# A change to a kernel

A Trainium2 kernel in raw Bass. Each change is traced through the code before it is run; then its result is given, and at the end why.

## The inputs

From the reference program:

~~~python
D_MODEL = 1024
BATCH = 1
SEQ = 256
DEPTH = 2
N_A = DEPTH // 2
N_B = DEPTH - N_A
POOL_WINDOWS = (2, 4, 8, 16)
POOL_GROUPS = len(POOL_WINDOWS)
GC = D_MODEL // POOL_GROUPS
N_HEADS = 16
HEAD_DIM = D_MODEL // N_HEADS
D_FF = 4 * D_MODEL
Q_BLOCK = 128
EPS = 1e-6
DEPTH_2 = 1
D_MIX = D_MODEL
D_CONV = D_MIX // 2
D_ATTN = D_MIX - D_CONV
CONV_WIDTH = 3
CONV_GROUPS = 8
HEAD_DIM_2 = 64
V_DIM = 2 * HEAD_DIM_2
N_HEADS_2 = D_ATTN // V_DIM
Q_WIDTH = N_HEADS_2 * 2 * HEAD_DIM_2
D_IN = 3 * D_CONV + 2 * Q_WIDTH + N_HEADS_2 * V_DIM
N_EXPERT_GROUPS = 4
EXPERTS_PER_GROUP = 8
TOP_K = 2
D_EXPERT = D_MODEL // 2
_drawn_inputs = setup_inputs
def setup_inputs(seed=0):
    out = dict(first_inputs(seed))
    for name, value in second_inputs(seed + 1).items():
        if name != "x":
            out[name + "_2"] = value
    return out
def setup_inputs(seed=0):
    import zlib
    import numpy as np
    out = dict(_drawn_inputs(seed))
    spreads = {}
    factors = {'attn_norm_g_2': 3.504,
     'conv_out_g_2': 12.953,
     'q_norm_g_2': 7.354,
     'k_norm_g_2': 8.0,
     'lambda_q1_2': 6.329,
     'lambda_k1_2': 5.414,
     'lambda_q2_2': 4.479,
     'lambda_k2_2': 8.0,
     'attn_subln_g_2': 8.0,
     'ffn_norm_g_2': 4.293}
    for name, (base, spread) in spreads.items():
        noise = np.random.default_rng([zlib.crc32(name.encode()), seed]).standard_normal(out[name].shape)
        drawn = base * np.exp(spread * noise) if base else spread * noise
        out[name] = __import__('jax').numpy.asarray(drawn.astype(out[name].dtype))
    for name, factor in factors.items():
        out[name] = (out[name] * factor).astype(out[name].dtype)
    return out
~~~

## The kernel

This version passes the check below. Parts that the changes do not touch are left out, as marked.

~~~python
from contextlib import ExitStack
import concourse.bass as bass
import numpy as np
from concourse import mybir
P = 128
D = 1024
T = 256
TT = T // P
KD = D // P
FF = 4096
COLS = 512
EPS = 1e-6
NEG = -1e30
HEADS, DH = 16, 64
# ... lines 15 to 20 left out
BATCH = P // SLOTS
GROUPS = NG * NE // BATCH
PASSES = T // SLOTS
RING = 4
# ... lines 25 to 32 left out
C_IDENT, C_NTRI, C_NONE, C_STRICT, C_CAUSAL, C_BEFORE, C_ONES, C_BLOCK, C_IOTA, C_RANK, C_END = (
# ... lines 34 to 36 left out
    row, col = i[:, None], i[None, :]
# ... lines 38 to 55 left out
S_GAINS, S_POOLG, S_QKG, S_CONVW, S_CONVG, S_SUBG, S_LAM, S_ROUTER, SMALL_END = (
# ... lines 57 to 72 left out
N_MLP = (1, 25)
N_KV = 17
N_WO = 23
N_IN = 41
N_WOUT = 47
N_MOE = 49
ROW_CHUNKS = {N_KV + 4, N_KV + 5, N_WO, N_WO + 1, N_IN + 2, N_WOUT, N_WOUT + 1}
PAIRS = RING // 2
# ... lines 81 to 86 stand in the diff
UNITS = TT * HEADS2
UNIT_STEP = {GATED + 3 * (u // 2) + u % 2: u for u in range(UNITS)}
# ... lines 89 to 108 left out
def build(nc, a, out):
    ctx = ExitStack()
    with ctx:
        def sem(name):
            return ctx.enter_context(nc.semaphore(name))
# ... lines 114 to 120 left out
        def sb(name, shape, dt=F32):
            return at(name, shape, region(4 * int(np.prod(shape[1:]))), dt)
        K = 1024
# ... lines 124 to 129 left out
        gains = packed[:, S_GAINS:S_POOLG].rearrange("p (g k) -> p g k", k=KD)
# ... lines 131 to 136 left out
        wr = packed[:, S_ROUTER:SMALL_END].rearrange("p (k e) -> p k e", k=KD)
        row = sb("row", [P, D])
# ... lines 139 to 150 stand in the diff
        small = sb("small", [P, 320])
        posm = sb("posm", [P, TT, NG * NE])
        comb = sb("comb", [P, TT, NG * NE])
# ... lines 154 to 158 left out
        w_hi = at("w_hi", [P, 4, 1024], w_base, F32R)
        w_lo = at("w_lo", [P, 4, 1024], w_base + 16 * K, F32R)
        mixT_hi = at("mixT_hi", [P, KD, T], w_base + 32 * K, F32R)
        mixT_lo = at("mixT_lo", [P, KD, T], w_base + 40 * K, F32R)
        hT_hi = at("hT_hi", [P, KD, T], w_base + 48 * K, F32R)
        hT_lo = at("hT_lo", [P, KD, T], w_base + 56 * K, F32R)
# ... lines 165 to 170 left out
        aT_hi = at("aT_hi", [P, 4, T], kqv + 8 * K, F32R)
        aT_lo = at("aT_lo", [P, 4, T], kqv + 12 * K, F32R)
        rT = at("rT", [P, 4, T], kqv + 16 * K)
        aT = at("aT", [P, 4, T], kqv + 20 * K)
        scratch = region(20 * K + 64)
        mg = at("mg", [P, TT, D], scratch)
# ... lines 177 to 186 left out
        ps = ctx.enter_context(nc.psum_tensor("ps", [P, 8, COLS], F32))
        acc = ps[:, 0:4, :].rearrange("p (t b) c -> p t (b c)", t=TT)
        def wk(b):
            return ps[:, 4 + b, :]
        ident = consts[:, C_IDENT:C_IDENT + P]
# ... lines 192 to 195 left out
        before = consts[:, C_BEFORE:C_BEFORE + P]
        ones = consts[:, C_ONES:C_ONES + P]
# ... lines 198 to 201 left out
        kT = kbuf[:, :].rearrange("p (k t) -> p k t", k=KD)
        qT = qbuf[:, :].rearrange("p (k t) -> p k t", k=KD)
# ... lines 204 to 214 left out
        o2 = h[:, :, 0:COLS]
        a2 = h[:, 0, COLS:D].rearrange("p (b t) -> p b t", b=2)
# ... lines 217 to 222 stand in the diff
        act_r = moe[:, 768:1280]
        act_s = moe[:, 1280:1792]
# ... lines 225 to 236 left out
        lo_ready = sem("lo_ready")
        quarters_used = sem("quarters_used")
        chunks_used = sem("chunks_used")
        row_loaded = sem("row_loaded")
        q_hi = sem("q_hi")
        q_lo = sem("q_lo")
# ... lines 243 to 252 left out
        dve_order = sem("dve_order")
        pe_order = sem("pe_order")
        x_ready = sem("x_ready")
# ... lines 256 to 261 stand in the diff
        hT_lo_ready = sem("hT_lo_ready")
        m_ready = sem("m_ready")
# ... lines 264 to 266 left out
        mg_ready = sem("mg_ready")
        r2_ready = sem("r2_ready")
        scaled = sem("scaled")
        relu_ready = sem("relu_ready")
        sq_hi = sem("sq_hi")
        sq_full = sem("sq_full")
        sq_ready = sem("sq_ready")
        proj_done = sem("proj_done")
        proj_taken = sem("proj_taken")
        v_taken = sem("v_taken")
# ... lines 277 to 283 left out
        oT_ready = sem("oT_ready")
# ... lines 285 to 347 left out
        def quarter(n, f):
            if n in ROW_CHUNKS:
                return slot(n)[:, 1024 * f:1024 * (f + 1)].rearrange("p (k w) -> p k w", k=KD)
            return slot(n).rearrange("p (k w) -> p k w", k=KD)[:, :, f * P:(f + 1) * P]
        def mlp_quarter(n, j, f):
            if j % 2:
                return slot(n)[:, 1024 * f:1024 * (f + 1)].rearrange("p (k w) -> p k w", k=KD)
            return slot(n).rearrange("p (k w) -> p k w", k=KD)[:, :, f * P:(f + 1) * P]
        def ahead_of(n, f):
            return n + (f + AHEAD) // 4, (f + AHEAD) % 4
# ... lines 358 to 477 left out
        def _(pe):
            mm = nc.tensor.matmul
            def mm3(out, lhs, rhs, start, stop, **kw):
                (a_hi, a_lo), (b_hi, b_lo) = lhs, rhs
                mm(out, a_hi, b_hi, start=start, stop=False, skip_group_check=True)
                mm(out, a_hi, b_lo, start=False, stop=False, skip_group_check=True)
                return mm(out, a_lo, b_hi, start=False, stop=stop, skip_group_check=True)
            def arrived(n):
                pe.wait_ge(slot_loaded[n % RING], 16 * (n // RING + 1))
            def split(n, f, i=0):
                pe.wait_ge(lo_ready, i * QI + (4 * (n - 1) + f + 1))
            def transposes(src, ready, count):
                for s in range(TT):
                    pe.wait_ge(ready, count - 1 + s)
                    for k in range(KD):
                        c = (k % 2) * T + s * P
# ... lines 494 to 504 stand in the diff
                for kk in range(2):
                    k = 2 * f + kk
                    for s in range(TT):
# ... lines 508 to 515 stand in the diff
                for k in (2 * b, 2 * b + 1):
                    for s in range(TT):
                        last = mm(wk(b)[:, (k % 2) * T + s * P:(k % 2) * T + T], h[:, s, k * P:(k + 1) * P],
# ... lines 519 to 524 left out
            for s in range(TT):
                for g in range(4):
                    for c in range(2):
                        last = mm(acc[:, s, 256 * g:256 * g + 256], yT[:, 2 * g + c, s * P:(s + 1) * P], pw[:, 2 * g + c, :],
                                  start=(c == 0), stop=(c == 1))
# ... lines 530 to 578 stand in the diff
                r, m = 64 * (i % 2), i // 2
                z = zbank(i)
                mm(z[:, 0:T], kT[r:r + 64, m, 0:P], qT[r:r + 64, m, :], start=True, stop=False, skip_group_check=True)
# ... lines 582 to 604 left out
            pe.wait_ge(v_taken, 4)
            for i in range(HEADS + 3):
# ... lines 607 to 610 left out
                if 2 <= i < HEADS + 2:
# ... lines 612 to 635 stand in the diff
                    mm(ps[:, 4, :], blockmean, sq2[:, 0:COLS], start=True, stop=True)
                    mm(ps[:, 5, :], blockmean, sq2[:, COLS:D], start=True, stop=True).then_inc(ms2_done, 1)
                elif i == 1:
                    pe.wait_ge(ms2_ready, 1)
                    mm(ps[:, 4, :], blockmean, sq2[:, 0:COLS], start=True, stop=True)
                    mm(ps[:, 5, :], blockmean, sq2[:, COLS:D], start=True, stop=True).then_inc(ms2_done, 1)
# ... lines 642 to 676 left out
            def turn_output(s):
                pe.wait_ge(o2n_ready, s + 1)
                pe.wait_ge(conv_gated, 4) if s == 0 else pe.wait_ge(ms2_ready, 6)
                for hd in range(4):
                    last = nc.tensor.transpose(ps[:, 4 + s, hd * P:(hd + 1) * P], o2[:, s, hd * VD:(hd + 1) * VD], ident)
                last.then_inc(o2T_done, 1)
# ... lines 683 to 698 stand in the diff
                    token_major([ps[:, 6 + s, :] for s in range(TT)], p - 8)
                elif p < OUT:
# ... lines 701 to 809 left out
        def _(act):
            order = Order(act, act_order)
            fn = nc.scalar.activation
            turns = [0]
            def sum_squares(src, s, scale=1.0):
                fn(h[:, s, :], src, ACT.Square, scale=scale, accum_out=ss[:, s:s + 1]).then_inc(ss_ready, 1)
            def rsqrt():
                act.wait_ge(ms_ready, turns[0] + 1)
                order(fn(lnv[:, :], ms[:, :], ACT.Ln))
                fn(r0[:, :], lnv[:, :], ACT.Exp, scale=-0.5).then_inc(r0_ready, 1)
                turns[0] += 1
            def pre_norm(x_count):
                for s in range(TT):
# ... lines 823 to 843 stand in the diff
                act.wait_ge(quarters_used, i * QI + (4 * n + f - 3))
                fn(w_hi[:, f, :].rearrange("p (k w) -> p k w", k=KD), src, ACT.Copy).then_inc(hi_ready, 1)
            def ahead(n, f):
                n, f = ahead_of(n, f)
                if n < N_MOE:
                    split(n, f, quarter(n, f))
            def ahead_step(p):
                p += AHEAD
                if p < STEPS:
                    n, f = step_quarter(p)
                    if f == 0:
                        act.wait_ge(slot_loaded[n % RING], 16 * (n // RING + 1))
                    act.wait_ge(quarters_used, 4 * N_IN + p - 3)
                    fn(w_hi[:, p % 4, :].rearrange("p (k w) -> p k w", k=KD), quarter(n, f), ACT.Copy).then_inc(hi_ready, 1)
# ... lines 858 to 867 left out
            for s in range(TT):
                act.wait_ge(scaled, s + 1)
                sum_squares(mg[:, s, :], s)
            rsqrt()
# ... lines 872 to 906 stand in the diff
            for i in range(HEADS + 4):
                if i < HEADS:
                    act.wait_ge(absz_ready, i + 1)
                    order(fn(att[:, 1, i % 3, :], att[:, 0, i % 3, :], ACT.Exp))
                    fn(att[:, 1, i % 3, :], att[:, 1, i % 3, :], ACT.Ln, bias=1.0).then_inc(log_ready, 1)
                if 2 <= i < HEADS + 2:
                    act.wait_ge(arg_done, i - 1)
                    fn(att[:, 3, (i - 2) % 3, :], ps[:, (i - 2) % 6, 0:384], ACT.Exp).then_inc(prob_ready, 1)
                if i >= 4 and i % 2 == 0:
                    m = (i - 4) // 2
# ... lines 917 to 928 stand in the diff
                return buf if i < 2 else buf[:, (i - 2) * T:(i - 1) * T]
            def wide_rsqrt(i):
                act.wait_ge(ms2_done, i + 1)
                src = ps[:, 4:6, :].rearrange("p b c -> p (b c)") if i < 2 else ps[:, 5, 0:T]
                fn(part(wms, i), src, ACT.Copy, bias=EPS).then_inc(ms2_ready, 1)
# ... lines 934 to 936 left out
            def squares(i):
                act.wait_ge(quarters_used, 4 * (N_IN + 1 + i))
                src = ps[:, 2 * i:2 * i + 2, :].rearrange("p b c -> p (b c)")
# ... lines 940 to 951 left out
            for p in range(STEPS):
                if p in UNIT_STEP:
# ... lines 954 to 956 left out
                    for c in range(2):
                        fn(e2[:, u % 2, c, 0:nk], ps[:, c, 0:nk], ACT.Exp, bias=st2[:, u % 2, c:c + 1],
                           accum_out=st2[:, u % 2, 2 + c:3 + c]).then_inc(e2_ready, 1)
                if p - 2 in UNIT_STEP:
# ... lines 961 to 963 left out
                    fn(a2T[:, u % 2, 0:nk], ps[:, 2, 0:nk], ACT.Copy).then_inc(a2T_ready, 1)
                if p == OUT + 1:
# ... lines 966 to 972 stand in the diff
                    act.wait_ge(quarters_used, 4 * N_IN + GATED)
                    for s in range(TT):
                        fn(v2[:, s, :], ps[:, 6 + s, :], ACT.Copy).then_inc(v2_ready, 1)
                if GATED < p <= OUT:
                    r, f = (p - 1 - GATED) % 3, (p - 1 - GATED) // 3
                    if r == 0:
                        act.wait_ge(quarters_used, 4 * N_IN + p)
# ... lines 980 to 1035 left out
        def _(dve):
# ... lines 1037 to 1040 left out
            def rsqrt():
                i = turns[0]
                dve.wait_ge(ss_ready, 2 * i + 2)
                ve.tensor_scalar(ms[:, :], ss[:, :], 1.0 / D, EPS, ALU.mult, ALU.add).then_inc(ms_ready, 1)
                dve.wait_ge(r0_ready, i + 1)
                order(ve.tensor_tensor(r1[:, :], r0[:, :], r0[:, :], ALU.mult))
                order(ve.scalar_tensor_tensor(r1[:, :], r1[:, :], -0.5, ms[:, :], ALU.mult, ALU.mult))
                order(ve.scalar_tensor_tensor(rstd[:, :], r1[:, :], 1.5, r0[:, :], ALU.add, ALU.mult))
                turns[0] += 1
            def normalise():
                rsqrt()
                for s in range(TT):
                    ve.tensor_scalar(h[:, s, :], x[:, s, :], rstd[:, s:s + 1], None, ALU.mult).then_inc(h_ready, 1)
            def add_to_x():
                rsqrt()
                for s in range(TT):
                    ve.scalar_tensor_tensor(x[:, s, :], mg[:, s, :], rstd[:, s:s + 1], x[:, s, :], ALU.mult, ALU.add)\
# ... lines 1058 to 1084 stand in the diff
                                 w_hi[:, f, :].rearrange("p (k w) -> p k w", k=KD).bitcast(F32), ALU.subtract).then_inc(lo_ready, 1)
            def ahead(n, f):
                n, f = ahead_of(n, f)
                if n < N_MOE:
                    split(n, f, quarter(n, f))
            def ahead_step(p):
                p += AHEAD
                if p < STEPS:
                    n, f = step_quarter(p)
                    dve.wait_ge(hi_ready, 4 * (N_IN - 1) + p + 1)
                    ve.tensor_tensor(w_lo[:, p % 4, :].rearrange("p (k w) -> p k w", k=KD), quarter(n, f),
                                     w_hi[:, p % 4, :].rearrange("p (k w) -> p k w", k=KD).bitcast(F32), ALU.subtract)\
                      .then_inc(lo_ready, 1)
# ... lines 1098 to 1109 left out
            for s in range(TT):
                dve.wait_ge(quarters_used, 2 * s + 2)
                ve.tensor_tensor(mg[:, s, :], acc[:, s, :], scale_row[:, :], ALU.mult).then_inc(scaled, 1)
            for s in range(TT):
                dve.wait_ge(ss_ready, 2 * turns[0] + s + 1)
# ... lines 1115 to 1151 stand in the diff
                    order(ve.tensor_scalar(att[:, 2, i % 3, :], ps[:, i % 6, 0:384], 0.0, None, ALU.max))
                    ve.scalar_tensor_tensor(att[:, 0, i % 3, :], att[:, 2, i % 3, :], -2.0, ps[:, i % 6, 0:384],
                                            ALU.mult, ALU.add).then_inc(absz_ready, 1)
                if 1 <= i <= HEADS:
                    dve.wait_ge(log_ready, i)
                    ve.tensor_tensor(att[:, 2, (i - 1) % 3, :], att[:, 2, (i - 1) % 3, :], att[:, 1, (i - 1) % 3, :],
                                     ALU.add).then_inc(lp_ready, 1)
                if i >= 4 and i % 2 == 0:
                    m = (i - 4) // 2
                    dve.wait_ge(oT_hi, m + 1)
# ... lines 1162 to 1173 stand in the diff
            order(ve.tensor_scalar(qg8[:, :], qkg[:, 0:1], DH ** -0.5, None, ALU.mult))
            order(ve.tensor_scalar(subg[:, :], subg[:, :], 1.0 - LAM_INIT, None, ALU.mult))
# ... lines 1176 to 1228 left out
            for p in range(STEPS):
                if p in UNIT_STEP:
                    u = UNIT_STEP[p]
                    dve.wait_ge(s2_done, u + 1)
                    ve.tensor_reduce(st2[:, u % 2, 0:2], ps[:, 0:2, 0:(u // 4 + 1) * P], AX.X, ALU.max,
# ... lines 1234 to 1240 stand in the diff
                    conv_input((p - GATED) // 3, p)
                if p in UNIT_STEP:
# ... lines 1243 to 1404 left out
~~~

## The check

Each version is built for the chip and then run in the instruction-level simulator with its race detector on. The run must end, and the outputs must be finite and agree with the reference within bounds. A version can fail by a data race, a semaphore race, a deadlock, NaN or inf, wrong values, a read of memory that it has not written, or a refusal by the build. The simulator fills memory that was never written with NaN and refuses most reads of bytes that still belong to an earlier tile.

## Change 1, to the kernel above

~~~diff
--- before.py
+++ after.py
@@ -81,6 +81,7 @@
 PAIR_ITERS = FF // COLS // PAIRS
 QI = 4 * RING
 AHEAD = 2
+HALVES = (8, 9, 17)
 GATED = 12
 OUT = 24
 STEPS = 32
@@ -139,12 +140,15 @@
         qg8 = sb("qg8", [P, 1])
         lam = sb("lam", [P, 8])
         ss = sb("ss", [P, 2])
+        ss4 = sb("ss4", [P, 4])
         ms = sb("ms", [P, 2])
         lnv = sb("lnv", [P, 2])
         r0 = sb("r0", [P, 2])
         r1 = sb("r1", [P, 2])
         rstd = sb("rstd", [P, 2])
         rstd2 = sb("rstd2", [P, 2])
+        rstd2s = sb("rstd2s", [P, 2])
+        rows = sb("rows", [P, T])
         st2 = sb("st2", [P, 2, 8])
         inv_sum = sb("inv_sum", [P, UNITS])
         sub = sb("sub", [P, 6, 8])
@@ -217,6 +221,7 @@
         a2T = h[:, 1, COLS:D].rearrange("p (b t) -> p b t", b=2)
         xrT = kbuf[:, :].rearrange("p (k t) -> p k t", k=KD)
         lgT = qbuf[0:NG + NG * NE, 0:T]
+        diag = small[:, 0:T].rearrange("p (s t) -> p s t", s=TT)
         G = moe[:, 0:256].rearrange("p (s c) -> p s c", s=TT)
         Gw = moe[:, 256:512].rearrange("p (s c) -> p s c", s=TT)
         S = moe[:, 512:768]
@@ -256,6 +261,16 @@
         ss_ready = sem("ss_ready")
         ms_ready = sem("ms_ready")
         r0_ready = sem("r0_ready")
+        half_done = sem("half_done")
+        post_squares = sem("post_squares")
+        post_ms = sem("post_ms")
+        post_r0 = sem("post_r0")
+        pre_squares = sem("pre_squares")
+        pre_ms = sem("pre_ms")
+        pre_r0 = sem("pre_r0")
+        diag_ready = sem("diag_ready")
+        rows_done = sem("rows_done")
+        rows_ready = sem("rows_ready")
         h_ready = sem("h_ready")
         hT_banks = sem("hT_banks")
         hT_hi_ready = sem("hT_hi_ready")
@@ -494,11 +509,25 @@
                         last = nc.tensor.transpose(wk(k // 2)[:, c:c + P], src[:, s, k:D:KD], ident)
                         if s == 1 and k % 2:
                             last.then_inc(hT_banks, 1)
-            def channel_major(out, b, ops, ready=None):
+            def turn_half(src, s, ready, count, bank):
+                pe.wait_ge(ready, count)
+                for k in range(KD):
+                    last = nc.tensor.transpose(ps[:, bank + k // 4, (k % 4) * P:(k % 4 + 1) * P], src[:, s, k:D:KD], ident)
+                    if k % 4 == 3:
+                        last.then_inc(hT_banks, 1)
+            def channel_half(out, b, s, turn, fresh=True):
+                w = [q[:, b, :].rearrange("p (k w) -> p k w", k=KD) for q in (w_hi, w_lo)]
+                t = slice(s * P, (s + 1) * P)
+                for k in range(KD):
+                    if k % 4 == 0:
+                        pe.wait_ge(hT_lo_ready, 4 * turn + 2 * s + k // 4 + 1)
+                    last = mm3(out[:, t], [q[:, k, :] for q in w], [q[:, k, t] for q in (hT_hi, hT_lo)],
+                               s == 0 and k == 0 and fresh, s == 1 and k == KD - 1)
+                if s == 1:
+                    last.then_inc(quarters_used, 1)
+            def channel_major(out, b, ops):
                 w = [q[:, b, :].rearrange("p (k w) -> p k w", k=KD) for q in (w_hi, w_lo)]
                 for k in range(KD):
-                    if ready is not None:
-                        ready(k)
                     last = mm3(out, [q[:, k, :] for q in w], [q[:, k, :] for q in ops], k == 0, k == KD - 1)
                 last.then_inc(quarters_used, 1)
             def token_major(outs, f):
@@ -508,8 +537,6 @@
                         last = mm3(outs[s], [q[:, k, s * P:(s + 1) * P] for q in (hT_hi, hT_lo)],
                                    [q[:, f, kk * COLS:(kk + 1) * COLS] for q in (w_hi, w_lo)], k == 0, k == KD - 1)
                 last.then_inc(quarters_used, 1)
-            def hT_tile(turn):
-                return lambda k: pe.wait_ge(hT_lo_ready, 4 * turn + k // 2 + 1) if k % 2 == 0 else None
             pe.wait_ge(poolm_loaded, 16)
             pe.wait_ge(h_ready, 2)
             for b in range(4):
@@ -530,49 +557,81 @@
                     if g % 2:
                         last.then_inc(quarters_used, 1)
             def mlp(layer, turn, x_count):
+                n0 = N_MLP[layer]
+                def up(j, i):
+                    for f in range(4):
+                        split(n0 + 2 * j, f, i)
+                        channel_major(wk(f)[:, 0:T], f, (hT_hi, hT_lo))
+                def down(j, i):
+                    for s in range(TT):
+                        for f in range(4):
+                            if s == 0:
+                                split(n0 + 2 * j + 1, f, i)
+                                pe.wait_ge(sq_ready, i * (4 * PAIRS) + (32 * layer + 4 * j + f + 1))
+                            for half in range(2):
+                                last = mm3(acc[:, s, half * COLS:(half + 1) * COLS],
+                                           [q[:, f, s * P:(s + 1) * P] for q in (aT_hi, aT_lo)],
+                                           [q[:, f, half * COLS:(half + 1) * COLS] for q in (w_hi, w_lo)], False, False)
+                            if s == 1:
+                                last.then_inc(quarters_used, 1)
+                            elif f == 3:
+                                last.then_inc(half_done, 1)
+                turn_half(x, 0, x_ready, x_count - 1, 0)
+                if layer == 0:
+                    turn_half(x, 1, x_ready, x_count, 2)
+                for s in range(TT):
+                    for f in range(4):
+                        if s == 0:
+                            split(n0, f)
+                        channel_half(wk(f), f, s, turn)
+                        if s == 0 and f == 2 and layer:
+                            turn_half(x, 1, x_ready, x_count, 2)
                 for s in range(TT):
                     for half in range(2):
                         mm(acc[:, s, half * COLS:(half + 1) * COLS], zero_t[:, 0:P], zero_t[:, 0:COLS],
                            start=True, stop=True)
-                transposes(x, x_ready, x_count)
-                pe.wait_ge(hT_lo_ready, 4 * turn + 4)
-                n0 = N_MLP[layer]
-                with pe.Fori(0, PAIR_ITERS) as i:
-                    for j in range(PAIRS):
-                        n = n0 + 2 * j
-                        for f in range(4):
-                            split(n, f, i)
-                            channel_major(wk(f)[:, 0:T], f, (hT_hi, hT_lo))
-                        for f in range(4):
-                            split(n + 1, f, i)
-                            pe.wait_ge(sq_ready, i * (4 * PAIRS) + (32 * layer + 4 * j + f + 1))
-                            for s in range(TT):
-                                for half in range(2):
-                                    last = mm3(acc[:, s, half * COLS:(half + 1) * COLS],
-                                               [q[:, f, s * P:(s + 1) * P] for q in (aT_hi, aT_lo)],
-                                               [q[:, f, half * COLS:(half + 1) * COLS] for q in (w_hi, w_lo)], False, False)
-                            last.then_inc(quarters_used, 1)
+                with pe.Fori(0, PAIR_ITERS - 1) as i:
+                    down(0, i)
+                    up(1, i)
+                    down(1, i)
+                    up(0, i + 1)
+                down(0, PAIR_ITERS - 1)
+                up(1, PAIR_ITERS - 1)
+                down(1, PAIR_ITERS - 1)
             pe.wait_ge(scaled, 2)
             pe.wait_ge(zero_ready, 1)
             pe.wait_ge(consts_loaded, 16)
             mlp(0, 0, 2)
-            transposes(h, h_ready, 4)
-            for t in range(16):
+            turn_half(x, 0, x_ready, 3, 0)
+            for s in range(TT):
+                for f in range(4):
+                    if s == 0:
+                        split(N_KV, f)
+                    channel_half(wk(f), f, s, 1)
+                    if s == 0 and f == 2:
+                        turn_half(x, 1, x_ready, 4, 2)
+                    if s == 1 and f == 2:
+                        pe.wait_ge(diag_ready, 2)
+                        for c in range(TT):
+                            last = mm(wk(2)[:, T + c * P:T + (c + 1) * P], ones, diag[:, c, :], start=False, stop=True,
+                                      skip_group_check=True)
+                        last.then_inc(rows_done, 1)
+            for t in range(4, 16):
                 n, f = N_KV + t // 4, t % 4
-                if 4 <= t < 8 or t >= 12:
+                if t < 8 or t >= 12:
                     pe.wait_ge(proj_taken, t - 3)
                 split(n, f)
                 if t < 8:
-                    channel_major(ps[:, f, 0:T], f, (hT_hi, hT_lo), ready=hT_tile(1) if t == 0 else None)
+                    channel_major(wk(f)[:, 0:T], f, (hT_hi, hT_lo))
                 else:
                     if t == 8:
                         pe.wait_ge(q_lo, 4)
-                    channel_major(wk(f)[:, 0:T], f, (mixT_hi, mixT_lo))
+                    channel_major(ps[:, f, 0:T], f, (mixT_hi, mixT_lo))
             pe.wait_ge(proj_taken, 8)
             for i in range(2):
                 for f in range(4):
                     split(N_KV + 4 + i, f)
-                    token_major([acc[:, s, i * COLS:(i + 1) * COLS] for s in range(TT)], f)
+                    token_major([wk(2 * s + i) for s in range(TT)], f)
             def zbank(i):
                 return ps[:, i % 6, :]
             def scores(i):
@@ -612,24 +671,30 @@
                     args(i - 2)
                 if i >= 3:
                     weighted(i - 3)
-            def project(m):
-                for s in range(TT):
+            def project(m, tokens=range(TT)):
+                for s in tokens:
                     for half in range(2):
                         last = mm3(acc[:, s, half * COLS:(half + 1) * COLS],
                                    [q[:, m, s * P:(s + 1) * P] for q in (mixT_hi, mixT_lo)],
                                    [q[:, m % 4, half * COLS:(half + 1) * COLS] for q in (w_hi, w_lo)],
                                    m == 0, m == KD - 1)
-                last.then_inc(quarters_used, 1)
+                if 1 in tokens:
+                    last.then_inc(quarters_used, 1)
+                elif m == KD - 1:
+                    last.then_inc(half_done, 1)
             pe.wait_ge(prob_ready, HEADS)
-            for m in range(KD):
-                split(N_WO + m // 4, m % 4)
+            for m in range(4):
+                split(N_WO, m)
                 if m % 2 == 0:
                     pe.wait_ge(oT_ready, m + 2)
                 project(m)
-            pe.wait_ge(mg_ready, 4)
-            pe.wait_ge(ss_ready, 12)
+            pe.wait_ge(oT_ready, KD)
+            for s in range(TT):
+                for m in range(4, KD):
+                    if s == 0:
+                        split(N_WO + 1, m % 4)
+                    project(m, [s])
             mlp(1, 2, 6)
-            transposes(h, h_ready, 6)
             def mean_squares(i):
                 pe.wait_ge(sq2_ready, i + 1)
                 if i == 0:
@@ -683,16 +748,24 @@
             def bank_free(p):
                 r, f = (p - 2 - GATED) % 3, (p - 2 - GATED) // 3
                 return (xc_ready, cu_ready, conv_gated)[r], f + 1
-            for p in range(STEPS):
+            turn_half(h, 0, h_ready, 3, 4)
+            for s in range(TT):
+                for f in range(4):
+                    if s == 0:
+                        pe.wait_ge(lo_ready, 4 * (N_IN - 1) + f + 1)
+                    channel_half(ps[:, f // 2, f % 2 * T:f % 2 * T + T], f, s, 3, f % 2 == 0)
+                if s == 0:
+                    turn_half(h, 1, h_ready, 4, 6)
+            for p in range(4, STEPS):
                 if p in UNIT_STEP:
                     scores2(UNIT_STEP[p])
                 if p == OUT:
                     out2(UNITS - 1)
                     pe.wait_ge(cu_ready, 4)
-                pe.wait_ge(lo_ready, 4 * (N_IN - 1) + p + 1)
+                if p >= 4:
+                    pe.wait_ge(lo_ready, 4 * (N_IN - 1) + p + 1)
                 if p < 4:
-                    channel_major(ps[:, p // 2, (p % 2) * T:(p % 2) * T + T], p % 4, (hT_hi, hT_lo),
-                                  ready=hT_tile(3) if p == 0 else None)
+                    pass
                 elif p < 8:
                     channel_major(ps[:, p // 2, (p % 2) * T:(p % 2) * T + T], p % 4, (hT_hi, hT_lo))
                 elif p < GATED:
@@ -823,21 +896,35 @@
                     act.wait_ge(x_ready, x_count - 1 + s) if x_count else act.wait_ge(x_loaded, 16)
                     sum_squares(x[:, s, :], s)
                 rsqrt()
-            def post_norm(chunks, turn, pre_scale=None):
-                act.wait_ge(quarters_used, 4 * chunks)
-                for s in range(TT):
-                    if s == 1:
-                        act.wait_ge(mg_ready, 2 * turn - 1)
-                    sum_squares(acc[:, s, :], s, 1.0 if pre_scale is None else pre_scale[:, s:s + 1])
-                rsqrt()
-            def take_hT(turn, gain, dst, ready, again=False):
-                for b in range(4):
-                    act.wait_ge(hT_banks, 4 * turn + b + 1)
-                    if again:
-                        act.wait_ge(hT_lo_ready, 4 * turn + b + 1)
-                    for k in (2 * b, 2 * b + 1):
-                        last = fn(dst[:, k, :], wk(b)[:, (k % 2) * T:(k % 2) * T + T], ACT.Copy, scale=gains[:, gain, k:k + 1])
-                    last.then_inc(ready, 1)
+            def post_half(edge, chunks, s, scale):
+                if s == 0:
+                    act.wait_ge(half_done, HALVES[edge])
+                else:
+                    act.wait_ge(mg_ready, 4 * edge + 4)
+                for half in range(2):
+                    if s == 0 and half == 1:
+                        act.wait_ge(mg_ready, 4 * edge + 1)
+                    fn(h[:, s, half * COLS:(half + 1) * COLS], acc[:, s, half * COLS:(half + 1) * COLS], ACT.Square,
+                       scale=scale[:, s:s + 1] if scale is not None else 1.0 / 32,
+                       accum_out=ss4[:, 2 * s + half:2 * s + half + 1]).then_inc(post_squares, 1)
+            def post_rsqrt(edge, s):
+                act.wait_ge(post_ms, 2 * edge + s + 1)
+                order(fn(lnv[:, s:s + 1], ms[:, s:s + 1], ACT.Ln))
+                fn(r0[:, s:s + 1], lnv[:, s:s + 1], ACT.Exp, scale=-0.5).then_inc(post_r0, 1)
+            def pre_half(edge, s):
+                act.wait_ge(x_ready, 2 * edge + 3 + s)
+                fn(h[:, s, :], x[:, s, :], ACT.Square, scale=1.0 / 32, accum_out=ss[:, s:s + 1]).then_inc(pre_squares, 1)
+            def pre_rsqrt(edge, s):
+                act.wait_ge(pre_ms, 2 * edge + s + 1)
+                order(fn(lnv[:, s:s + 1], ms[:, s:s + 1], ACT.Ln))
+                fn(r0[:, s:s + 1], lnv[:, s:s + 1], ACT.Exp, scale=-0.5).then_inc(pre_r0, 1)
+            def take_half(turn, s, bank, gain):
+                for b in range(2):
+                    act.wait_ge(hT_banks, 4 * turn + 2 * s + b + 1)
+                    for k in range(4 * b, 4 * b + 4):
+                        last = fn(hT_hi[:, k, s * P:(s + 1) * P], ps[:, bank + b, (k % 4) * P:(k % 4 + 1) * P], ACT.Copy,
+                                  scale=gains[:, gain, k:k + 1])
+                    last.then_inc(hT_hi_ready, 1)
             def split(n, f, src, i=0):
                 if f == 0:
                     act.wait_ge(slot_loaded[n % RING], i * 16 + 16 * (n // RING + 1))
@@ -872,35 +959,70 @@
             act.wait_ge(consts_loaded, 16)
             fn(identr[:, :], ident, ACT.Copy).then_inc(maskr_ready, 1)
             fn(strictr[:, :], strict, ACT.Copy).then_inc(maskr_ready, 1)
-            def mlp(layer, turn, x_count):
-                take_hT(turn, 0 if layer == 0 else 3, hT_hi, hT_hi_ready)
-                pre_norm(x_count)
+            def edge_to_mlp(edge, chunks, n, turn, gain, scale):
+                post_half(edge, chunks, 0, scale)
+                post_rsqrt(edge, 0)
+                for f in range(3):
+                    split(n, f, quarter(n, f))
+                take_half(turn, 0, 0, gain)
+                post_half(edge, chunks, 1, scale)
+                split(n, 3, quarter(n, 3))
+                post_rsqrt(edge, 1)
+                pre_half(edge, 0)
+                take_half(turn, 1, 2, gain)
+                pre_half(edge, 1)
+                pre_rsqrt(edge, 0)
+                pre_rsqrt(edge, 1)
+            def mlp(layer):
                 n0 = N_MLP[layer]
-                with act.Fori(0, PAIR_ITERS) as i:
-                    for j in range(2 * PAIRS):
+                def square(j, f, i):
+                    n = n0 + j
+                    act.wait_ge(quarters_used, i * QI + (4 * n + f + 1))
+                    fn(rT[:, f, :], wk(f)[:, 0:T], ACT.Relu).then_inc(relu_ready, 1)
+                    act.wait_ge(relu_ready, i * (4 * PAIRS) + (32 * layer + 4 * (j // 2) + f + 1))
+                    fn(aT_hi[:, f, :], rT[:, f, :], ACT.Square).then_inc(sq_hi, 1)
+                def step(j, f, i):
+                    n2, f2 = ahead_of(n0 + j, f)
+                    split(n2, f2, mlp_quarter(n2, n2 - n0, f2), i)
+                    if j % 2 == 0:
+                        square(j, f, i)
+                square(0, 0, 0)
+                square(0, 1, 0)
+                step(0, 2, 0)
+                step(0, 3, 0)
+                with act.Fori(0, PAIR_ITERS - 1) as i:
+                    for j in (1, 2, 3):
                         for f in range(4):
-                            n = n0 + j
-                            n2, f2 = ahead_of(n, f)
-                            split(n2, f2, mlp_quarter(n2, n2 - n0, f2), i)
-                            if j % 2 == 0:
-                                act.wait_ge(quarters_used, i * QI + (4 * n + f + 1))
-                                fn(rT[:, f, :], wk(f)[:, 0:T], ACT.Relu).then_inc(relu_ready, 1)
-                                act.wait_ge(relu_ready, i * (4 * PAIRS) + (32 * layer + 4 * (j // 2) + f + 1))
-                                fn(aT_hi[:, f, :], rT[:, f, :], ACT.Square).then_inc(sq_hi, 1)
-                act.wait_ge(r2_ready, layer + 1)
-                post_norm(n0 + 16, 1 + 2 * layer, rstd2)
-            mlp(0, 0, 2)
-            pre_norm(4)
-            take_hT(1, 1, hT_hi, hT_hi_ready)
-            take_hT(1, 2, mixT_hi, q_hi, again=True)
-            for t in range(16):
+                            step(j, f, i)
+                    for f in range(4):
+                        if f < 2:
+                            n2, f2 = ahead_of(n0, f)
+                            split(n2, f2, mlp_quarter(n2, 0, f2), i + 1)
+                            square(0, f, i + 1)
+                        else:
+                            step(0, f, i + 1)
+                for j in (1, 2, 3):
+                    for f in range(4 if j < 3 else 2):
+                        step(j, f, PAIR_ITERS - 1)
+            take_half(0, 0, 0, 0)
+            for f in (2, 3):
+                split(1, f, quarter(1, f))
+            take_half(0, 1, 2, 0)
+            pre_norm(2)
+            mlp(0)
+            act.wait_ge(r2_ready, 1)
+            edge_to_mlp(0, N_MLP[0] + 16, N_KV, 1, 1, rstd2s)
+            for k in range(KD):
+                last = fn(mixT_hi[:, k, :].rearrange("p (s t) -> p s t", s=TT),
+                          ps[:, k // 4:4:2, (k % 4) * P:(k % 4 + 1) * P], ACT.Copy, scale=gains[:, 2, k:k + 1])
+                if k % 4 == 3:
+                    last.then_inc(q_hi, 1)
+            for t in range(2, 16):
                 n, f = N_KV + t // 4, t % 4
                 ahead(n, f)
-                act.wait_ge(quarters_used, 4 * n + f + 1)
-                if t < 8:
-                    fn(kT[:, t, :], ps[:, f, 0:T], ACT.Copy).then_inc(proj_taken, 1)
-                else:
-                    fn(qT[:, t - 8, :], wk(f)[:, 0:T], ACT.Copy, scale=DH ** -0.5).then_inc(proj_taken, 1)
+                if t == 3:
+                    act.wait_ge(rows_done, 1)
+                    fn(rows[:, :], wk(2)[:, T:2 * T], ACT.Copy).then_inc(rows_ready, 1)
             for n in (N_KV + 4, N_KV + 5):
                 for f in range(4):
                     ahead(n, f)
@@ -917,12 +1039,24 @@
                     act.wait_ge(o_done, m + 1)
                     fn(mixT_hi[:, m, :], wk(2 + m % 2)[:, 0:T], ACT.Copy).then_inc(oT_hi, 1)
             for n in (N_WO, N_WO + 1):
-                for f in range(4):
+                for f in range(4 if n == N_WO else 2):
                     ahead(n, f)
-            post_norm(N_WO + 2, 2)
-            mlp(1, 2, 6)
-            pre_norm(8)
-            take_hT(3, 4, hT_hi, hT_hi_ready)
+            edge_to_mlp(1, N_WO + 2, N_MLP[1], 2, 3, None)
+            mlp(1)
+            post_half(2, N_IN, 0, rstd2s)
+            post_rsqrt(2, 0)
+            split(N_IN, 0, quarter(N_IN, 0))
+            pre_half(2, 0)
+            pre_rsqrt(2, 0)
+            split(N_IN, 1, quarter(N_IN, 1))
+            post_half(2, N_IN, 1, rstd2s)
+            take_half(3, 0, 4, 4)
+            post_rsqrt(2, 1)
+            for f in (2, 3):
+                split(N_IN, f, quarter(N_IN, f))
+            pre_half(2, 1)
+            pre_rsqrt(2, 1)
+            take_half(3, 1, 6, 4)
             act.wait_ge(lam_dots, 1)
             fn(lam[:, 2:4], lam[:, 0:2], ACT.Exp).then_inc(lam_exp, 1)
             def part(buf, i):
@@ -966,7 +1100,8 @@
                     output_rsqrt(1)
                 if p == 4 or p == 8:
                     squares(p // 8)
-                ahead_step(p)
+                if p >= 2:
+                    ahead_step(p)
                 if p == 6 or p == 10:
                     wide_rsqrt(p // 8)
                 if p == GATED:
@@ -1058,27 +1193,52 @@
                       .then_inc(x_ready, 1)
                 xs[0] += 2
                 dve.wait_ge(x_ready, xs[0])
-            def post_norm(chunks, turn, pre_scale=None):
-                dve.wait_ge(row_loaded, 16 * turn)
-                dve.wait_ge(quarters_used, 4 * chunks)
-                for s in (1, 0):
-                    if s == 0:
-                        dve.wait_ge(ss_ready, 2 * turns[0] + 1)
-                    if pre_scale is None:
-                        last = ve.tensor_tensor(mg[:, s, :], acc[:, s, :], row[:, :], ALU.mult)
+            def post_half(edge, chunks, s, scaled2):
+                dve.wait_ge(row_loaded, 16 * (edge + 1))
+                if s == 0:
+                    dve.wait_ge(half_done, HALVES[edge])
+                else:
+                    dve.wait_ge(quarters_used, 4 * chunks)
+                for half in (1, 0):
+                    if s == 0 and half == 0:
+                        dve.wait_ge(post_squares, 4 * edge + 1)
+                    c = slice(half * COLS, (half + 1) * COLS)
+                    if scaled2:
+                        last = ve.scalar_tensor_tensor(mg[:, s, c], acc[:, s, c], rstd2[:, s:s + 1], row[:, c], ALU.mult, ALU.mult)
                     else:
-                        last = ve.scalar_tensor_tensor(mg[:, s, :], acc[:, s, :], pre_scale[:, s:s + 1], row[:, :], ALU.mult, ALU.mult)
+                        last = ve.tensor_tensor(mg[:, s, c], acc[:, s, c], row[:, c], ALU.mult)
                     last.then_inc(mg_ready, 1)
-                dve.wait_ge(mg_ready, 2 * turn)
-                add_to_x()
+            def newton(s):
+                order(ve.tensor_tensor(r1[:, s:s + 1], r0[:, s:s + 1], r0[:, s:s + 1], ALU.mult))
+                order(ve.scalar_tensor_tensor(r1[:, s:s + 1], r1[:, s:s + 1], -0.5, ms[:, s:s + 1], ALU.mult, ALU.mult))
+                order(ve.scalar_tensor_tensor(rstd[:, s:s + 1], r1[:, s:s + 1], 1.5, r0[:, s:s + 1], ALU.add, ALU.mult))
+            def post_mean(edge, s):
+                dve.wait_ge(post_squares, 4 * edge + 2 * s + 2)
+                ve.scalar_tensor_tensor(ms[:, s:s + 1], ss4[:, 2 * s:2 * s + 1], EPS, ss4[:, 2 * s + 1:2 * s + 2], ALU.add, ALU.add)\
+                  .then_inc(post_ms, 1)
+            def post_add(edge, s):
+                dve.wait_ge(post_r0, 2 * edge + s + 1)
+                newton(s)
+                dve.wait_ge(mg_ready, 4 * edge + 2 * s + 2)
+                ve.scalar_tensor_tensor(x[:, s, :], mg[:, s, :], rstd[:, s:s + 1], x[:, s, :], ALU.mult, ALU.add)\
+                  .then_inc(x_ready, 1)
+            def pre_mean(edge, s):
+                dve.wait_ge(pre_squares, 2 * edge + s + 1)
+                ve.tensor_scalar(ms[:, s:s + 1], ss[:, s:s + 1], EPS, None, ALU.add).then_inc(pre_ms, 1)
+            def pre_half(edge, s):
+                pre_mean(edge, s)
+                dve.wait_ge(pre_r0, 2 * edge + s + 1)
+                newton(s)
+            def take_half(turn, s, bank, gain):
+                for b in range(2):
+                    dve.wait_ge(hT_hi_ready, 4 * turn + 2 * s + b + 1)
+                    for k in range(4 * b, 4 * b + 4):
+                        t = slice(s * P, (s + 1) * P)
+                        last = lower(hT_lo[:, k, t], ps[:, bank + b, (k % 4) * P:(k % 4 + 1) * P], gains[:, gain, k:k + 1],
+                                     hT_hi[:, k, t])
+                    last.then_inc(hT_lo_ready, 1)
             def lower(dst, src, gain, upper):
                 return ve.scalar_tensor_tensor(dst, src, gain, upper.bitcast(F32), ALU.mult, ALU.subtract)
-            def take_hT(base, gain, upper, dst, hi, ready):
-                for b in range(4):
-                    dve.wait_ge(hi, base + b + 1)
-                    for k in (2 * b, 2 * b + 1):
-                        last = lower(dst[:, k, :], wk(b)[:, (k % 2) * T:(k % 2) * T + T], gains[:, gain, k:k + 1], upper[:, k, :])
-                    last.then_inc(ready, 1)
             def split(n, f, src, i=0):
                 dve.wait_ge(hi_ready, i * QI + (4 * (n - 1) + f + 1))
                 ve.tensor_tensor(w_lo[:, f, :].rearrange("p (k w) -> p k w", k=KD), src,
@@ -1115,37 +1275,97 @@
                 order(ve.tensor_tensor(mg[:, s, :], mg[:, s, :], row[:, :], ALU.mult))
             add_to_x()
             dve.wait_ge(consts_loaded, 16)
-            def mlp(layer, turn):
-                take_hT(4 * turn, 0 if layer == 0 else 3, hT_hi, hT_lo, hT_hi_ready, hT_lo_ready)
-                rsqrt()
-                ve.tensor_tensor(rstd2[:, :], rstd[:, :], rstd[:, :], ALU.mult).then_inc(r2_ready, 1)
+            def square_rstd():
+                dve.wait_ge(dve_order, order.base + order.n)
+                order(ve.tensor_tensor(rstd2[:, :], rstd[:, :], rstd[:, :], ALU.mult))
+                ve.tensor_scalar(rstd2s[:, :], rstd2[:, :], 1.0 / 32, None, ALU.mult).then_inc(r2_ready, 1)
+            def edge_to_mlp(edge, chunks, n, turn, gain, scaled2):
+                post_half(edge, chunks, 0, scaled2)
+                post_mean(edge, 0)
+                post_add(edge, 0)
+                split(n, 0, quarter(n, 0))
+                post_half(edge, chunks, 1, scaled2)
+                take_half(turn, 0, 0, gain)
+                for f in (1, 2):
+                    split(n, f, quarter(n, f))
+                post_mean(edge, 1)
+                post_add(edge, 1)
+                split(n, 3, quarter(n, 3))
+                take_half(turn, 1, 2, gain)
+                pre_half(edge, 0)
+                pre_half(edge, 1)
+            def mlp(layer):
                 n0 = N_MLP[layer]
-                with dve.Fori(0, PAIR_ITERS) as i:
-                    for j in range(2 * PAIRS):
+                def square(j, f, i):
+                    done = 32 * layer + 4 * (j // 2) + f
+                    dve.wait_ge(relu_ready, i * (4 * PAIRS) + (done + 1))
+                    ve.tensor_tensor(aT[:, f, :], rT[:, f, :], rT[:, f, :], ALU.mult).then_inc(sq_full, 1)
+                    dve.wait_ge(sq_full, i * (4 * PAIRS) + (done + 1))
+                    dve.wait_ge(sq_hi, i * (4 * PAIRS) + (done + 1))
+                    ve.tensor_tensor(aT_lo[:, f, :], aT[:, f, :], aT_hi[:, f, :].bitcast(F32), ALU.subtract)\
+                      .then_inc(sq_ready, 1)
+                def step(j, f, i):
+                    n2, f2 = ahead_of(n0 + j, f)
+                    split(n2, f2, mlp_quarter(n2, n2 - n0, f2), i)
+                    if j % 2 == 0:
+                        square(j, f, i)
+                square(0, 0, 0)
+                square(0, 1, 0)
+                step(0, 2, 0)
+                step(0, 3, 0)
+                with dve.Fori(0, PAIR_ITERS - 1) as i:
+                    for j in (1, 2, 3):
                         for f in range(4):
-                            n2, f2 = ahead_of(n0 + j, f)
-                            split(n2, f2, mlp_quarter(n2, n2 - n0, f2), i)
-                            if j % 2 == 0:
-                                done = 32 * layer + 4 * (j // 2) + f
-                                dve.wait_ge(relu_ready, i * (4 * PAIRS) + (done + 1))
-                                ve.tensor_tensor(aT[:, f, :], rT[:, f, :], rT[:, f, :], ALU.mult).then_inc(sq_full, 1)
-                                dve.wait_ge(sq_full, i * (4 * PAIRS) + (done + 1))
-                                dve.wait_ge(sq_hi, i * (4 * PAIRS) + (done + 1))
-                                ve.tensor_tensor(aT_lo[:, f, :], aT[:, f, :], aT_hi[:, f, :].bitcast(F32), ALU.subtract)\
-                                  .then_inc(sq_ready, 1)
+                            step(j, f, i)
+                    for f in range(4):
+                        if f < 2:
+                            n2, f2 = ahead_of(n0, f)
+                            split(n2, f2, mlp_quarter(n2, 0, f2), i + 1)
+                            square(0, f, i + 1)
+                        else:
+                            step(0, f, i + 1)
+                for j in (1, 2, 3):
+                    for f in range(4 if j < 3 else 2):
+                        step(j, f, PAIR_ITERS - 1)
                 dve.wait_ge(r2_ready, layer + 1)
-                post_norm(n0 + 16, 1 + 2 * layer, rstd2)
-            mlp(0, 0)
-            normalise()
-            take_hT(4, 1, hT_hi, hT_lo, hT_hi_ready, hT_lo_ready)
-            take_hT(0, 2, mixT_hi, mixT_lo, q_hi, q_lo)
-            for n in range(N_KV, N_KV + 6):
+            take_half(0, 0, 0, 0)
+            for f in (2, 3):
+                split(1, f, quarter(1, f))
+            take_half(0, 1, 2, 0)
+            rsqrt()
+            square_rstd()
+            mlp(0)
+            edge_to_mlp(0, N_MLP[0] + 16, N_KV, 1, 1, True)
+            for s in range(TT):
+                ve.tensor_scalar(diag[:, s, :], ident, rstd[:, s:s + 1], None, ALU.mult).then_inc(diag_ready, 1)
+            for k in range(KD):
+                if k % 4 == 0:
+                    dve.wait_ge(q_hi, k // 4 + 1)
+                last = lower(mixT_lo[:, k, :].rearrange("p (s t) -> p s t", s=TT),
+                             ps[:, k // 4:4:2, (k % 4) * P:(k % 4 + 1) * P], gains[:, 2, k:k + 1],
+                             mixT_hi[:, k, :].rearrange("p (s t) -> p s t", s=TT))
+                if k % 2:
+                    last.then_inc(q_lo, 1)
+            for t in range(16):
+                n, f = N_KV + t // 4, t % 4
+                if t >= 2:
+                    ahead(n, f)
+                if t == 0:
+                    dve.wait_ge(rows_ready, 1)
+                dve.wait_ge(quarters_used, 4 * n + f + 1)
+                if t < 8:
+                    ve.tensor_tensor(kT[:, t, :], wk(f)[:, 0:T], rows[:, :], ALU.mult).then_inc(proj_taken, 1)
+                else:
+                    ve.scalar_tensor_tensor(qT[:, t - 8, :], ps[:, f, 0:T], DH ** -0.5, rows[:, :], ALU.mult, ALU.mult)\
+                      .then_inc(proj_taken, 1)
+            for n in (N_KV + 4, N_KV + 5):
                 for f in range(4):
                     ahead(n, f)
             for i in range(2):
                 dve.wait_ge(quarters_used, 4 * (N_KV + 5 + i))
                 for s in range(TT):
-                    ve.tensor_copy(v[:, s, i * COLS:(i + 1) * COLS], acc[:, s, i * COLS:(i + 1) * COLS]).then_inc(v_taken, 1)
+                    ve.tensor_scalar(v[:, s, i * COLS:(i + 1) * COLS], wk(2 * s + i), rstd[:, s:s + 1], None, ALU.mult)\
+                      .then_inc(v_taken, 1)
             for i in range(HEADS + 4):
                 if i < HEADS:
                     dve.wait_ge(z_done, i + 1)
@@ -1162,12 +1382,28 @@
                     ve.tensor_tensor(mixT_lo[:, m, :], wk(2 + m % 2)[:, 0:T], mixT_hi[:, m, :].bitcast(F32), ALU.subtract)\
                       .then_inc(oT_ready, 1)
             for n in (N_WO, N_WO + 1):
-                for f in range(4):
+                for f in range(4 if n == N_WO else 2):
                     ahead(n, f)
-            post_norm(N_WO + 2, 2)
-            mlp(1, 2)
-            normalise()
-            take_hT(12, 4, hT_hi, hT_lo, hT_hi_ready, hT_lo_ready)
+            edge_to_mlp(1, N_WO + 2, N_MLP[1], 2, 3, False)
+            square_rstd()
+            mlp(1)
+            post_half(2, N_IN, 0, True)
+            post_mean(2, 0)
+            post_add(2, 0)
+            split(N_IN, 0, quarter(N_IN, 0))
+            pre_half(2, 0)
+            ve.tensor_scalar(h[:, 0, :], x[:, 0, :], rstd[:, 0:1], None, ALU.mult).then_inc(h_ready, 1)
+            post_half(2, N_IN, 1, True)
+            split(N_IN, 1, quarter(N_IN, 1))
+            take_half(3, 0, 4, 4)
+            post_mean(2, 1)
+            post_add(2, 1)
+            split(N_IN, 2, quarter(N_IN, 2))
+            pre_half(2, 1)
+            ve.tensor_scalar(h[:, 1, :], x[:, 1, :], rstd[:, 1:2], None, ALU.mult).then_inc(h_ready, 1)
+            split(N_IN, 3, quarter(N_IN, 3))
+            take_half(3, 1, 6, 4)
+            xs[0] = 8
             for c in range(2):
                 order(ve.tensor_tensor(lamv[:, 2 * c, :], lamv[:, 2 * c, :], lamv[:, 2 * c + 1, :], ALU.mult))
                 order(ve.tensor_reduce(lam[:, c:c + 1], lamv[:, 2 * c, :], AX.X, ALU.add))
@@ -1234,7 +1470,8 @@
                                      negate=True).then_inc(nm_ready, 1)
                 if GATED < p <= OUT and (p - GATED) % 3 == 0:
                     conv_gate((p - GATED) // 3 - 1, p)
-                ahead_step(p)
+                if p >= 2:
+                    ahead_step(p)
                 if p == 6 or p == 10:
                     normed(p // 8)
                 if GATED < p <= OUT and (p - GATED) % 3 == 2:
~~~

### Trace

1. The hunks, in order.
- `HALVES = (8, 9, 17)`: thresholds for the new `half_done`.
- New SBUF tensors `ss4`, `rstd2s`, `rows`; the view `diag` over `small[:, 0:T]`; ten new semaphores.
- PE: `turn_half` transposes one token half into two banks; `channel_half` projects one half; `hT_tile` goes; `mlp` is rotated into `up` and `down`, with the zeroing of `acc` moved later.
- PE, KV stage: K moves to `wk(f)`, Q to `ps[:, f]`, V to `wk(2*s+i)`; a `ones` by `diag` matmul goes into `wk(2)[:, T:2T]`.
- PE: `project` is split by token half; the waits on `mg_ready` 4 and `ss_ready` 12 go; the second-part prologue is done by halves.
- ScalarE: `post_half`, `pre_half`, `take_half`, `edge_to_mlp`, rotated `mlp`, a `mixT_hi` copy on `q_hi`. The KV loop becomes `range(2, 16)`, loses its `kT`/`qT` copies and its `quarters_used` wait, and gains the copy into `rows`.
- VectorE: the matching halves, `diag`, `mixT_lo` on `q_lo`, and the `kT`, `qT`, `v` evacuations scaled by `rows` or `rstd`.
- `ahead_step` starts at p = 2 on both engines.

2. `half_done`. `down` increments once per call (s = 0, f = 3). `FF // COLS` is 8 and `PAIRS` is 2, so `PAIR_ITERS` is 4: three trips of two calls plus two tail calls give 8. `project(7, [0])` makes 9. Layer 1 adds 8, giving 17. `HALVES` agrees.

3. `quarters_used`. Four increments come before chunk 1 (`if g % 2` over two s). Each chunk still gives four: `channel_half` at s = 1, `down` at s = 1. Before chunk `N_IN`, quarter f of chunk n therefore brings the count to 4n + f + 1. Chunk 16 ends at 68, which is `4 * chunks` for edge 0. KV quarters t = 0..3 give 69, 70, 71, 72.

4. Can the later increments starve `split`? ScalarE's `split(n, f)` waits for 4n + f − 3, the same quarter of chunk n − 1. In `edge_to_mlp(0, ...)`, `split(17, 0..2)` wait for 65..67, which `down` at s = 1 reaches with no further help from ScalarE. `split(17, 3)` waits for 68. PE's `split(17, 3)` needs `lo_ready` 68 after `turn_half(x, 1, x_ready, 4, 2)`. VectorE runs `post_add(0, 1)` (x_ready 4) and then `split(17, 3)`, whose `hi_ready` comes before ScalarE's `post_rsqrt(edge, 1)`. No cycle forms here.

5. Edge 0, banks 0 to 3. `turn_half(x, 0, x_ready, 3, 0)` overwrites `acc[:, 0]`. x_ready 3 follows `post_add(0, 0)`, which waited on `mg_ready` 2 and, through `post_mean`, on `post_squares` 2. Both readers are done. The `mg_ready` counts 4·edge + 1, + 2, + 4 assume a start at zero and no other increments; the printed lines show only `post_half` incrementing it. ScalarE and VectorE alternate on banks 0 and 1: VectorE takes half 1 while ScalarE takes half 0, then `post_squares` 1 and `mg_ready` 1 swap them. ScalarE reads s = 1 after `mg_ready` 4. Ordered.

6. Zeroing of `acc` in `mlp`. It follows `channel_half(.., s = 1)`, which waited on `hT_lo_ready` 4·turn + 4, so the transposed data in banks 0 to 3 has been taken by both engines. At the KV stage those banks stay until t = 8 waits on `q_lo` 4, which follows `q_hi` 2. Closed.

7. Flags in `channel_half`. At s = 0, k = 0 the start clears the written-bits of bank `wk(f)`; columns 128..255 at s = 1 are then overwritten first and accumulated after. The `diag` matmul with `start=False` lands on columns 256..511 of bank 6, whose bits that start cleared, so it overwrites. The Trainium skill, page "PSUM — Partial Sum Buffer", states this idiom for groups on disjoint columns. Values hold.

8. `rows` and bank 6. `wk(2)` is `ps[:, 6]`. PE order at s = 1: f = 2 (count 71), the two `diag` matmuls (`rows_done` 1), f = 3 (count 72). ScalarE at t = 3 runs `ahead(17, 3)`, waits on `rows_done`, and reads `wk(2)[:, 256:512]`. Is that read reachable? At t = 2 `ahead(17, 2)` is `split(18, 0)`, waiting for 69; at t = 3 `split(18, 1)` waits for 70. Both come without `rows`. VectorE at t = 0 waits on `rows_ready`, so its read of bank 6 at t = 2 follows ScalarE's. PE's next write of bank 6, t = 6, waits on `proj_taken` 3, after that read. Ordered.

9. K and Q evacuation, by trip. PE t = 4 waits on `proj_taken` 1 and `lo_ready` 69. VectorE t = 0, 1 evacuate; t = 2 runs `split(18, 0)` (lo_ready 69), then evacuates. PE t = 5 needs `lo_ready` 70 from VectorE t = 3, given before its wait on 72. VectorE t = 4 runs `split(18, 2)`, needing ScalarE's wait on 71, then waits on 73. No cycle. PE t = 8..11 write banks 0..3; t = 12 waits on `proj_taken` 9, the evacuation of t = 8. V writes banks 4..7 after `proj_taken` 8, the last K read. Last trip t = 15: VectorE waits on 84 and reads bank 3; later PE waits on `v_taken` 4, which VectorE increments behind it.

10. `w_hi` reuse. ScalarE's removed wait guarded only the copies; `split` keeps its own. `w_hi[:, f]` is also read by VectorE's `split`, which precedes PE's use through `lo_ready`. Closed.

11. The small statistics. `h[:, s]` is written by ScalarE in `post_half` and again in `pre_half`; the chain `post_squares`, `post_ms`, `post_r0`, `x_ready` lies between. `ms[:, s]` is read by `newton` under `order` before `pre_mean` rewrites it, and ScalarE's Ln read precedes `post_r0`. `rstd[:, s]` is read by `post_add` (increments `x_ready`) and rewritten by `pre_half`'s `newton` after `pre_r0`, which descends from `x_ready`. `diag` reads `rstd` after ordered `newton`. The scale 1/32 squared is 1/1024 = 1/D. `order` itself is left out.

12. Edge 1. `pe.wait_ge(prob_ready, HEADS)` frees banks 0..3 for `project`. For m = 4..7 at s = 0, `split(24, m % 4)` needs ScalarE's wait on 93 + f, given by `project(0..3)`. ScalarE's aheads cover (23,2) to (24,3); `edge_to_mlp` continues at (25,0). Each quarter is split once. `mlp` ends at (n0+15, 3): the tail j = 3, f = 1 gives n0 + 3 + 12. `square_rstd` rewrites `rstd2s` long after ScalarE's last read.

13. Edge 2. `h_ready` is 2 after the pool stage, `normalise()` before KV is gone, so 3 and 4 match. `turn_half(h, 0, h_ready, 3, 4)` writes banks 4, 5. `channel_half` then writes `ps[:, f // 2]`, banks 0 and 1, which are `acc[:, 0]`, read before x_ready 7. For f = 1, `fresh` is false and bank 0's bits were cleared at f = 0. At p = 4 PE writes bank 2, `acc[:, 1]`, after `h_ready` 4. ScalarE's `pre_half(2, 0)` writes `h[:, 0]` before VectorE does, by `pre_squares`. At p = 8 banks 6, 7 are rewritten after `hT_lo_ready` 16.

14. `ss_ready`. The later `rsqrt` calls count by `turns`, which both engines now advance three times before the second part; the later uses are left out. Lines 1098 to 1109 and the other users of `small` and `row_loaded` are left out too.

15. Weighing. Every moved read traced has a semaphore chain, and the counts agree. The riskiest new access is ScalarE's read of bank 6 into `rows`, closed by `dve.wait_ge(rows_ready, 1)` and `pe.wait_ge(proj_taken, t - 3)`. The remaining risk is a race or a stale count in lines left out. The forecast is a pass.

Verdict before the run: it passes the check (chance of passing: 57 in 100).

### Result

The version passed the check.

## Why change 1 passed

A near version failed with a data race:

~~~text
PsumBankConflict: PSUM bank conflict (core 0): DVE READ(ps) and the earlier Activation READ(ps) both use PSUM bank 0, partitions 0-31, and nothing orders them: the earlier instruction is Activation instruction #200 and engine DVE is only synchronized with Activation instructions through #198.
Prior Instruction I-5537 : ACT Activation out=[dt.float32r@mixT_hi_80_set+768:[[2048, 128], [1, 256]]] in=[dt.float32@ps_set+384:[[4096, 128], [1024, 2], [1, 128]], 0, dt.float32@packed_54_set+19:[[746, 128], [1, 1]], 0] func=ActivationFunctionType.Copy  update:S[q_hi]++1
[cut]
~~~

From that version to this one:

~~~diff
--- before.py
+++ after.py
@@ -1016,5 +1016,5 @@
                 last = fn(mixT_hi[:, k, :].rearrange("p (s t) -> p s t", s=TT),
                           ps[:, k // 4:4:2, (k % 4) * P:(k % 4 + 1) * P], ACT.Copy, scale=gains[:, 2, k:k + 1])
-                if k % 2:
+                if k % 4 == 3:
                     last.then_inc(q_hi, 1)
             for t in range(2, 16):
@@ -1340,6 +1340,6 @@
                 ve.tensor_scalar(diag[:, s, :], ident, rstd[:, s:s + 1], None, ALU.mult).then_inc(diag_ready, 1)
             for k in range(KD):
-                if k % 2 == 0:
-                    dve.wait_ge(q_hi, k // 2 + 1)
+                if k % 4 == 0:
+                    dve.wait_ge(q_hi, k // 4 + 1)
                 last = lower(mixT_lo[:, k, :].rearrange("p (s t) -> p s t", s=TT),
                              ps[:, k // 4:4:2, (k % 4) * P:(k % 4 + 1) * P], gains[:, 2, k:k + 1],
~~~

The tightest place is the new `mixT` split, where both engines read `ps[:, k // 4:4:2, ...]`: banks 0 and 2 for k = 0..3, banks 1 and 3 for k = 4..7. The rule comes from the Trainium skill, page "PSUM — Partial Sum Buffer": two engines in one bank and quadrant collide, even read against read on disjoint columns. The message applies the same rule.

In the near version `q_hi` rose at every odd k. VectorE's k = 0 read waited for `q_hi` 1, which covers ScalarE's k = 0 and 1 only, while k = 2 and 3 still read bank 0. The prior instruction I-5537 reads `ps` at offset 384 = 3 × 128 and writes `mixT_hi` at 768 = 3 × 256, so it is k = 3, Activation #200. Then #198 is k = 1, the first increment. The DVE instruction is not printed; it is likely the k = 0 `lower`.

Here `if k % 4 == 3: last.then_inc(q_hi, 1)` fires after the last read of each bank pair. `dve.wait_ge(q_hi, k // 4 + 1)` lets VectorE into banks 0 and 2 once ScalarE has moved to 1 and 3, and into 1 and 3 at count 2. The chip was not run.

The trace in hindsight. Steps 2 to 9 and 12 to 13 carried the forecast with counts that recount correctly (8, 9, 17; 68 to 72; 84; 93 + f). The trace missed the closest risk: step 6 used `q_hi` 2 only to guard PE's overwrite of banks 0 to 3, and did not test ScalarE against VectorE in the `mixT` reads, as step 5 did for `acc`. Step 15 ranked bank 6 first instead. Steps 5 (`mg_ready` from zero), 11 (`order`), 13 (`h_ready` 2) and 14 (the first of three turns) rested on left-out lines. The pass settles those doubts for the simulator only.

To carry over. When a change re-lays PSUM data that ScalarE and VectorE both read, map each loop index to its banks and check that the handover semaphore rises after the first engine's last read of those banks, not after the columns the second engine needs.
